# Convolutional FFN re-chunked from three passes to two 1024-column passes, with the first operand set built during the output-projection stage

A Trainium2 kernel in Tile, reviewed for correctness before it was run.

## The reference

~~~python
import math
import jax, jax.numpy as jnp
from jax import lax
import numpy as np
D_MODEL = 1024
BATCH = 1
SEQ = 2048
DEPTH = 1
CHUNK = 64
Q_BLOCK = 2 * CHUNK
N_META = 16
HEAD_DIM = 64
SB_HEADS = 8
SB_WIDTH = SB_HEADS * HEAD_DIM
LRU_WIDTH = D_MODEL - SB_WIDTH
LRU_BLOCKS = 8
LRU_BLOCK_DIM = LRU_WIDTH // LRU_BLOCKS
LRU_C = 8.0
LRU_CONV = 4
D_FF = 2816
FFN_CONV = 3
IN_COLS = 3 * SB_WIDTH + 2 * LRU_WIDTH
EPS = 1e-6
kernel_name = "hymba_stickbreak_rglru_convffn"
def rmsnorm(x, g):
    xf = x.astype(jnp.float32)
    y = xf * lax.rsqrt(jnp.mean(xf * xf, axis=-1, keepdims=True) + EPS)
    return (y * g.astype(jnp.float32)).astype(x.dtype)
def causal_dwconv(x, w, b):
    k_w = w.shape[0]
    c = x.shape[-1]
    out = lax.conv_general_dilated(
        x, w[:, None, :].astype(x.dtype), window_strides=(1,), padding=[(k_w - 1, 0)],
        dimension_numbers=("NWC", "WIO", "NWC"), feature_group_count=c)
    return out + b.astype(x.dtype)
def stick_breaking(q, k, v):
    t_len = q.shape[2]
    scale = HEAD_DIM ** -0.5
    outs = []
    for blk in range(t_len // Q_BLOCK):
        q0 = blk * Q_BLOCK
        k_end = q0 + Q_BLOCK
        qb = q[:, :, q0:k_end]
        kb = k[:, :, :k_end]
        vb = v[:, :, :k_end]
        z = jnp.einsum("bhqd,bhkd->bhqk", qb, kb) * scale
        t_pos = q0 + jnp.arange(Q_BLOCK)[:, None]
        s_pos = jnp.arange(k_end)[None, :]
        mask = s_pos < t_pos
        log_keep = jnp.where(mask, jax.nn.log_sigmoid(-z), 0.0)
        after = lax.cumsum(log_keep, axis=3, reverse=True) - log_keep
        w = jnp.where(mask, jnp.exp(jax.nn.log_sigmoid(z) + after), 0.0)
        outs.append(jnp.einsum("bhqk,bhkd->bhqd", w, vb))
    return jnp.concatenate(outs, axis=2)
def rg_lru(xr, r, i, lam):
    log_a = -LRU_C * r * jax.nn.softplus(-lam.astype(jnp.float32))
    a = jnp.exp(log_a)
    b = jnp.sqrt(-jnp.expm1(2.0 * log_a)) * (i * xr)
    def combine(left, right):
        a1, b1 = left
        a2, b2 = right
        return a1 * a2, a2 * b1 + b2
    _, h = lax.associative_scan(combine, (a, b), axis=1)
    return h
def setup_inputs(seed: int = 0) -> dict:
    key = jax.random.key(seed)
    ks = jax.random.split(key, 24)
    f32 = jnp.float32
    def nrm(k, shape, scale):
        return jax.random.normal(k, shape, f32) * scale
    a8 = jax.random.uniform(ks[12], (DEPTH, LRU_WIDTH), f32, 0.9, 0.999)
    a_base = a8 ** (1.0 / LRU_C)
    lru_lambda = jnp.log(a_base) - jnp.log1p(-a_base)
    return {
        "x": nrm(ks[0], (BATCH, SEQ, D_MODEL), 1.0),
        "meta_tokens": nrm(ks[1], (N_META, D_MODEL), 1.0),
        "norm1_g": 1.0 + nrm(ks[2], (DEPTH, D_MODEL), 0.01),
        "w_in": nrm(ks[3], (DEPTH, D_MODEL, IN_COLS), D_MODEL ** -0.5),
        "q_norm_g": 1.0 + nrm(ks[4], (DEPTH, HEAD_DIM), 0.01),
        "k_norm_g": 1.0 + nrm(ks[5], (DEPTH, HEAD_DIM), 0.01),
        "conv_w": nrm(ks[6], (DEPTH, LRU_CONV, LRU_WIDTH), LRU_CONV ** -0.5),
        "conv_b": nrm(ks[7], (DEPTH, LRU_WIDTH), 0.01),
        "w_rg_a": nrm(ks[8], (DEPTH, LRU_BLOCKS, LRU_BLOCK_DIM, LRU_BLOCK_DIM), LRU_BLOCK_DIM ** -0.5),
        "b_rg_a": nrm(ks[9], (DEPTH, LRU_WIDTH), 0.01),
        "w_rg_i": nrm(ks[10], (DEPTH, LRU_BLOCKS, LRU_BLOCK_DIM, LRU_BLOCK_DIM), LRU_BLOCK_DIM ** -0.5),
        "b_rg_i": nrm(ks[11], (DEPTH, LRU_WIDTH), 0.01),
        "lru_lambda": lru_lambda,
        "w_out": nrm(ks[13], (DEPTH, D_MODEL, D_MODEL), D_MODEL ** -0.5),
        "norm2_g": 1.0 + nrm(ks[14], (DEPTH, D_MODEL), 0.01),
        "w_ffn_in": nrm(ks[15], (DEPTH, D_MODEL, 2 * D_FF), D_MODEL ** -0.5),
        "ffn_conv_w": nrm(ks[16], (DEPTH, FFN_CONV, 2 * D_FF), FFN_CONV ** -0.5),
        "ffn_conv_b": nrm(ks[17], (DEPTH, 2 * D_FF), 0.01),
        "w_ffn_out": nrm(ks[18], (DEPTH, D_FF, D_MODEL), D_FF ** -0.5),
    }
def reference(x, meta_tokens, norm1_g, w_in, q_norm_g, k_norm_g, conv_w, conv_b,
              w_rg_a, b_rg_a, w_rg_i, b_rg_i, lru_lambda, w_out, norm2_g,
              w_ffn_in, ffn_conv_w, ffn_conv_b, w_ffn_out):
    bsz, seq, d = x.shape
    total = seq + N_META
    t_pad = -(-total // Q_BLOCK) * Q_BLOCK
    meta = jnp.broadcast_to(meta_tokens[None].astype(x.dtype), (bsz, N_META, d))
    pad = jnp.zeros((bsz, t_pad - total, d), x.dtype)
    h = jnp.concatenate([meta, x, pad], axis=1)
    t_len = t_pad
    def to_heads(t):
        return t.reshape(bsz, t_len, SB_HEADS, HEAD_DIM).transpose(0, 2, 1, 3)
    for layer in range(DEPTH):
        hn = rmsnorm(h, norm1_g[layer])
        proj = hn @ w_in[layer]
        q, k, v, xr, yg = jnp.split(
            proj, [SB_WIDTH, 2 * SB_WIDTH, 3 * SB_WIDTH, 3 * SB_WIDTH + LRU_WIDTH], axis=-1)
        qh = rmsnorm(to_heads(q), q_norm_g[layer]).astype(jnp.float32)
        kh = rmsnorm(to_heads(k), k_norm_g[layer]).astype(jnp.float32)
        vh = to_heads(v).astype(jnp.float32)
        o_sb = stick_breaking(qh, kh, vh).transpose(0, 2, 1, 3).reshape(bsz, t_len, SB_WIDTH)
        xc = causal_dwconv(xr, conv_w[layer], conv_b[layer]).astype(jnp.float32)
        xblk = xc.reshape(bsz, t_len, LRU_BLOCKS, LRU_BLOCK_DIM)
        r_gate = jax.nn.sigmoid(
            jnp.einsum("btnc,ncd->btnd", xblk, w_rg_a[layer].astype(jnp.float32)).reshape(bsz, t_len, LRU_WIDTH)
            + b_rg_a[layer].astype(jnp.float32))
        i_gate = jax.nn.sigmoid(
            jnp.einsum("btnc,ncd->btnd", xblk, w_rg_i[layer].astype(jnp.float32)).reshape(bsz, t_len, LRU_WIDTH)
            + b_rg_i[layer].astype(jnp.float32))
        h_lru = rg_lru(xc, r_gate, i_gate, lru_lambda[layer])
        o_lru = jax.nn.gelu(yg.astype(jnp.float32), approximate=True) * h_lru
        mixed = jnp.concatenate([o_sb, o_lru], axis=-1).astype(h.dtype)
        h = h + mixed @ w_out[layer]
        hn2 = rmsnorm(h, norm2_g[layer])
        ug = causal_dwconv(hn2 @ w_ffn_in[layer], ffn_conv_w[layer], ffn_conv_b[layer])
        u, g = jnp.split(ug, [D_FF], axis=-1)
        h = h + (jax.nn.silu(g) * u) @ w_ffn_out[layer]
    return h[:, N_META:N_META + seq]
_drawn_inputs = setup_inputs
def setup_inputs(seed=0):
    import zlib
    import numpy as np
    out = dict(_drawn_inputs(seed))
    spreads = {}
    factors = {'norm1_g': 8.0,
     'q_norm_g': 51.186,
     'k_norm_g': 45.778,
     'b_rg_a': 47.665,
     'b_rg_i': 37.288,
     'norm2_g': 41.292,
     'ffn_conv_b': 40.565,
     'conv_b': 7.113}
    for name, (base, spread) in spreads.items():
        noise = np.random.default_rng([zlib.crc32(name.encode()), seed]).standard_normal(out[name].shape)
        drawn = base * np.exp(spread * noise) if base else spread * noise
        out[name] = __import__('jax').numpy.asarray(drawn.astype(out[name].dtype))
    for name, factor in factors.items():
        out[name] = (out[name] * factor).astype(out[name].dtype)
    return out
~~~

## The kernel before

This version passed the check below.

Parts that the change does not touch are left out, as marked.

~~~python
from contextlib import ExitStack
import concourse.bass as bass
import concourse.tile as tile
from concourse import mybir
from concourse._compat import with_exitstack
from concourse.masks import make_identity
F32 = mybir.dt.float32
F32R = mybir.dt.float32r
BF16 = mybir.dt.bfloat16
AF = mybir.ActivationFunctionType
ALU = mybir.AluOpType
AX = mybir.AxisListType
PSUM = bass.MemoryType.PSUM
P = 128
META = 16
SEQ = 2048
T = META + SEQ
D = 1024
KD = D // P
HEADS = 8
HD = 64
NT = SEQ // P
DFF = 2816
KF = DFF // P
EPS = 1e-6
LRU_C = 8.0
NH = 342
CW = 2 * NH
GELU_C = 0.7978845608028654
NEG = -1e30
def f(ap):
    return ap.bitcast(F32)
def chunks_of(n):
    k = -(-n // 512)
# ... lines 35 to 42 left out
def hymba_block(
    ctx: ExitStack,
    tc: tile.TileContext,
    x, meta, g1, w_in, gq, gk, conv_w, conv_b, w_a, b_a, w_i, b_i, lam,
    w_out, g2, w_f, fconv_w, fconv_b, w_fo, out,
):
# ... lines 49 to 52 left out
    def pool(stack, name, bufs=1, side=None, space=None):
        kw = {"reuse_waits": "tile"}
        if side is not None:
            kw["side"] = side
        if space is not None:
            kw["space"] = space
        return stack.enter_context(tc.tile_pool(name=name, bufs=bufs, **kw))
    dram = ctx.enter_context(tc.tile_pool(name="dram", bufs=1, space=bass.MemoryType.DRAM))
    qd = [dram.tile([2, P, T], F32, name=f"qd{j}") for j in range(4)]
    kd = [dram.tile([2, P, T], F32, name=f"kd{j}") for j in range(4)]
    vd = [dram.tile([1 + T, 2, HD], F32, name=f"vd{j}") for j in range(4)]
    od = {g: dram.tile([2, 4, P, META if g < 0 else 2 * P], F32, name=f"od{g + 1}") for g in range(-1, NT // 2)}
    old = dram.tile([4, P, T], F32, name="old")
    hres = dram.tile([SEQ, D], F32, name="hres")
    hnT = dram.tile([P, KD, 3 * CW], F32, name="hnT")
    pd = dram.tile([KF, P, SEQ], F32, name="pd")
    const = pool(ctx, "const", 1)
    ident = const.tile([P, P], F32, name="ident")
    make_identity(nc, ident)
    mhalf = const.tile([P, 4], F32, name="mhalf")
    nc.gpsimd.memset(mhalf, -0.5)
    def split_pool(h, l, src):
        nc.gpsimd.tensor_scalar(h, src, 1.0, 0.0, op0=ALU.mult, op1=ALU.add)
        nc.gpsimd.tensor_tensor(l, src, f(h), op=ALU.subtract)
    def transpose(dst, src):
        n = src.shape[0]
        nc.tensor.transpose(dst, src, ident[:n, :n])
    def mm_meta(ps, sM, mH, mL, first, last):
        if last:
            nc.tensor.matmul(ps[:META], lhsT=sM[:, 0], rhs=mL, start=False, stop=False)
        nc.tensor.matmul(ps[:3 * META], lhsT=sM.rearrange("p a t -> p (a t)"), rhs=mH, start=first, stop=last)
        if not last:
            nc.tensor.matmul(ps[:META], lhsT=sM[:, 0], rhs=mL, start=False, stop=False)
    def mm3(ps, sH, sL, mH, mL, first, last):
        nc.tensor.matmul(ps, lhsT=sH, rhs=mH, start=first, stop=False)
        nc.tensor.matmul(ps, lhsT=sH, rhs=mL, start=False, stop=False)
        nc.tensor.matmul(ps, lhsT=sL, rhs=mH, start=False, stop=last)
    heads = {}
    hb_stack = ExitStack()
    def load_head(hd, hb):
        j, hh = hd // 2, hd % 2
        rows = slice(hh * HD, hh * HD + HD)
        K2 = hb.tile([P, T], F32R, name="K2", tag="K2")
        dv = hb.tile([P, NT + 1, 2, HD], F32R, name="dv", tag="dv")
        nc.gpsimd.memset(f(dv[:, NT]), 0.0)
        cuts = [0, 4, 8, NT]
        for s0, s1 in zip(cuts, cuts[1:]):
            c0 = s0 * P + (META if s0 else 0)
            c1 = s1 * P + META
            for e in range(2):
                nc.sync.dma_start(f(K2[e * HD:(e + 1) * HD, c0:c1]), kd[j][e, rows, c0:c1])
            va = hb.tile([P, 9, HD], F32, name="va", tag="va")
            vb = hb.tile([P, 9, HD], F32, name="vb", tag="vb")
            m = s1 - s0
            for v, o in ((va, 1), (vb, 0)):
                nc.sync.dma_start(v[:, :m], vd[j][o + s0 * P:o + s1 * P, hh].rearrange("(s p) d -> p s d", p=P))
                if s1 == NT:
                    nc.sync.dma_start(v[:META, m], vd[j][o + NT * P:o + T, hh])
            parts = [(P, u, u + 4) for u in range(0, m, 4)] + ([(META, m, m + 1)] if s1 == NT else [])
            for n, u0, u1 in parts:
                nc.gpsimd.tensor_tensor(vb[:n, u0:u1], vb[:n, u0:u1], va[:n, u0:u1], op=ALU.subtract)
                split_pool(dv[:n, s0 + u0:s0 + u1, 0], dv[:n, s0 + u0:s0 + u1, 1], vb[:n, u0:u1])
        vl = hb.tile([NT + 1, HD], F32, name="vl", tag="vl")
        nc.sync.dma_start(vl[0:1], vd[j][META:META + 1, hh])
        nc.sync.dma_start(vl[1:], vd[j][META + P:1 + T:P, hh])
        vlT = hb.tile([P, NT + 1], F32, name="vlT", tag="vlT")
        nc.gpsimd.memset(vlT[HD:], 0.0)
        return j, rows, K2, dv, vlT, vl
    ps_mv = ExitStack()
    ps_tu = ExitStack()
    ptu = pool(ps_tu, "psTU", 2, side="right", space=PSUM)
    pmv = pool(ps_mv, "psMV", 1, space=PSUM)
    nbank = [0]
    def acc_bank():
        return pmv.tile([P, 512], F32, name="m", tag="m", bufs=3)
    def lru_bank():
        nbank[0] += 1
        if nbank[0] % 4 == 0:
            return pmv.tile([P, 512], F32, name="v", tag="v")
        return acc_bank()
    def tu_bank():
        nbank[0] += 1
        c = "tu"[nbank[0] % 2]
        return ptu.tile([P, 512], F32, name=c, tag=c)
    a1 = pool(hb_stack, "a1", 1, side="right")
    with ExitStack() as A:
        hp = pool(A, "hnT", 1)
        hnH = hp.tile([P, KD, T], F32R, name="hnH")
        hnL = hp.tile([P, KD, T], F32R, name="hnL")
        hnM = hp.tile([P, KD, 3, META], F32R, name="hnM")
# ... lines 143 to 146 left out
        def load_cut(src, n, fast):
            st = wp.tile([P, 3, P], F32, name="wst", tag="wst", bufs=4)
            nc.sync.dma_start(st[:, :n], src)
            h = wp.tile([P, 3, P], F32R, name="wh", tag="wh", bufs=10)
            l = wp.tile([P, 3, P], F32R, name="wl", tag="wl", bufs=10)
# ... lines 152 to 156 left out
            return h, l
        def load_qkv(j, fast=False):
            tiles = [load_cut(w_qkv[:, k, :, j * P:(j + 1) * P], 3, fast) for k in range(KD)]
            return [tuple(t.rearrange("p g c -> p (g c)") for t in hl) for hl in tiles]
# ... lines 161 to 171 left out
        def norm_tile(i, an, g1b):
            n, t0 = span(i)
            xt = an.tile([P, D], F32, name="xt", tag="xt")
# ... lines 175 to 177 left out
            junk = an.tile([P, D], BF16, name="junk", tag="junk", bufs=1)
            ssq = an.tile([P, 1], F32, name="ssq", tag="ssq", bufs=4)
            nc.scalar.activation(junk[:n], xt[:n], AF.Square, accum_out=ssq[:n])
            r = an.tile([P, 1], F32, name="rstd1", tag="rstd1", bufs=4)
# ... lines 182 to 195 left out
        def project(i, w, j):
            n, t0 = span(i)
            pq = (acc_bank() if j == 0 or i % 2 else tu_bank())[:, :384]
            qn = a1.tile([P, 256], F32, name="qn", tag="qn", bufs=2)
# ... lines 200 to 209 left out
            sq = a1.tile([P, 256], F32, name="sq", tag="sq")
            nc.scalar.activation(sq[:n], qk, AF.Square)
            ss = a1.tile([P, 4], F32, name="ss", tag="ss", bufs=2)
            nc.vector.tensor_reduce(ss[:n], sq[:n].rearrange("p (h d) -> p h d", d=HD), axis=AX.X, op=ALU.add)
            r = a1.tile([P, 4], F32, name="rs", tag="rs", bufs=2)
# ... lines 215 to 220 left out
            if i <= 1 or i % 4 == 1:
                vgrp["t"] = a1.tile([P, 4, 2, HD], F32, name="vt", tag="vt", bufs=2)
# ... lines 223 to 238 left out
        def turn(i, j, qn):
            n, t0 = span(i)
            if not grp:
                grp["t0"] = t0
                grp["pT"] = pmv.tile([P, 2, 256], F32, name="v", tag="v")
# ... lines 244 to 249 left out
            for s in range(2):
                hl = a1.tile([P, 2, 256], F32R, name="qk", tag="qk", bufs=2)
# ... lines 252 to 281 left out
        with ExitStack() as A1:
            an = pool(A1, "an", 2, side="right")
            g1b = an.tile([P, D], F32, name="g1b", bufs=1)
# ... lines 285 to 295 left out
            gG = const.tile([P, 1], F32, name="gG")
            gqk = const.tile([P, 2], F32, name="gqk")
# ... lines 298 to 302 left out
        with ExitStack() as A2:
            a2 = pool(A2, "a2", 1, side="right")
            NCH = 344
            SEG = 2 * NCH
            NS = T // SEG
            par = a2.tile([P, 4, 8], F32, name="par")
# ... lines 309 to 313 left out
            sp = a2.tile([P, 4], F32, name="sp")
            z1 = a2.tile([P, 4], F32, name="z1")
            z2 = a2.tile([P, 4], F32, name="z2")
            mx = a2.tile([P, 4], F32, name="mx")
# ... lines 318 to 331 left out
            spn = a2.tile([P, 4], F32, name="spn")
            nc.vector.tensor_scalar(spn, sp, -LRU_C, None, op0=ALU.mult)
            nc.vector.tensor_scalar(sp, sp, 0.5 * LRU_C, None, op0=ALU.mult)
            def load_gates(m):
                row = []
                for nm, wg in (("a", w_a), ("i", w_i)):
                    bd = wp.tile([P, 3, P], F32, name="wst", tag="wst", bufs=4)[:, 0]
# ... lines 339 to 341 left out
                    h = a2.tile([P, P], F32R, name=f"gw{nm}H", tag=f"gw{nm}H", bufs=1)
                    l = a2.tile([P, P], F32R, name=f"gw{nm}L", tag=f"gw{nm}L", bufs=1)
# ... lines 344 to 346 left out
            def lru_in(m, s, w, gw, halo):
                pm = par[:, m, :]
                xr = a2.tile([P, 3 + SEG], F32, name="xr", tag="xr", bufs=1)
# ... lines 350 to 360 left out
            def lru_gate(m, s, w):
                gy = a2.tile([P, SEG], F32, name="gy", tag="gy", bufs=2)
# ... lines 363 to 368 left out
                y2 = a2.tile([P, SEG], F32, name="y2", tag="y2")
                nc.scalar.activation(y2, gy, AF.Square)
                nc.vector.tensor_scalar(y2, y2, 0.044715, 1.0, op0=ALU.mult, op1=ALU.add)
                nc.gpsimd.tensor_tensor(y2, y2, gy, op=ALU.mult)
                nc.scalar.activation(y2, y2, AF.Sigmoid, scale=2 * GELU_C)
                nc.vector.tensor_tensor(gy, y2, gy, op=ALU.mult)
                return gy
            def lru_conv(m, s, xr):
                pm = par[:, m, :]
                xc = a2.tile([P, SEG], F32, name="xc", tag="xc", bufs=2)
                nc.vector.tensor_scalar(xc, xr[:, 3:3 + SEG], pm[:, 3:4], pm[:, 4:5], op0=ALU.mult, op1=ALU.add)
                for c in (2, 1, 0):
                    nc.vector.scalar_tensor_tensor(xc, xr[:, c:c + SEG], pm[:, c:c + 1], xc, op0=ALU.mult, op1=ALU.add)
                xcH = a2.tile([P, SEG], F32R, name="xcH", tag="xcH")
                xcL = a2.tile([P, SEG], F32R, name="xcL", tag="xcL")
                split_pool(xcH, xcL, xc)
                halo = a2.tile([P, 3], F32, name="halo", tag="halo", bufs=2)
                nc.vector.tensor_copy(halo, xr[:, SEG:SEG + 3])
                return halo, (xc, xcH, xcL)
            def lru_rest(m, s, gw, gy, conv, prev_h):
# ... lines 389 to 391 left out
                for gi in (1, 0):
                    gt = a2.tile([P, SEG], F32, name=f"gt{gi}", tag=f"gt{gi}")
                    for c in range(2):
                        pg = tu_bank()[:, :NCH]
                        sl = slice(c * NCH, (c + 1) * NCH)
                        mm3(pg, gw[gi][0], gw[gi][1], xcH[:, sl], xcL[:, sl], True, True)
                        nc.scalar.activation(gt[:, sl], pg, AF.Sigmoid, bias=pm[:, 5 + gi:6 + gi])
                    gates[gi] = gt
                r, ig = gates[0], gates[1]
                nc.gpsimd.tensor_tensor(ig, ig, xc, op=ALU.mult)
                a0 = a2.tile([P, SEG], F32, name="a0", tag="y2")
                a = r
                nc.scalar.activation(a0, r, AF.Exp, scale=spn[:, m:m + 1])
                nc.scalar.activation(r, r, AF.Tanh, scale=sp[:, m:m + 1])
                nc.scalar.activation(xc, r, AF.Sqrt)
                nc.vector.scalar_tensor_tensor(r, a0, 1.0, r, op0=ALU.add, op1=ALU.mult)
                nc.vector.tensor_tensor(r, r, a0, op=ALU.add)
                nc.vector.scalar_tensor_tensor(a, r, 2.0, a0, op0=ALU.subtract, op1=ALU.mult, reverse0=True)
                nc.vector.scalar_tensor_tensor(xc, a0, 1.0, xc, op0=ALU.add, op1=ALU.mult)
                nc.gpsimd.tensor_tensor(ig, ig, xc, op=ALU.mult)
                nc.vector.tensor_tensor_scan(
                    a, a, ig, initial=0.0 if s == 0 else prev_h,
                    op0=ALU.mult, op1=ALU.add)
                end = a2.tile([P, 1], F32, name="end", tag="end", bufs=2)
                nc.vector.tensor_copy(end, a[:, SEG - 1:SEG])
# ... lines 417 to 421 left out
            for m in range(4):
                gw = load_gates(m)
                for s in range(NS):
# ... lines 425 to 430 left out
                    if s == NS - 2:
                        wn = load_lru(m + 1) if m < 3 else load_qkv(1, fast=True)
                w = wn
            prev_h = lru_rest(*late, prev_h)
        hbE = pool(hb_stack, "hbE", 1, side="right")
        hq = pool(hb_stack, "hq", 1, side="right")
        def before(j, i):
            if j == 2 and i == 0:
                heads[0] = load_head(0, hbE)
        qkv_run([1, 2, 3], w, before, None, A.close)
    fp = pool(ctx, "fw", 1)
    fw = fp.tile([P, 4, 2 * KF], F32, name="fw")
    mM = fp.tile([P, KD, 3, META], F32R, name="mM")
    nc.gpsimd.memset(f(mM), 0.0)
    mB = [fp.tile([P, KD, P], F32R, name=f"mB{a}") for a in range(2)]
    wo_stack = ExitStack()
    wop = pool(wo_stack, "wo", 1)
    woH = wop.tile([P, KD, D], F32R, name="woH")
    woL = wop.tile([P, KD, D], F32R, name="woL")
    def mix(mH, mL, src, t0, n):
        g, c0 = (-1, 0) if t0 < META else divmod(t0 - META, 2 * P)
        for a, d in enumerate((od[g][0, :, :, c0:c0 + n], od[g][1, :, :, c0:c0 + n], old[:, :, t0:t0 + n])):
            nc.sync.dma_start(src[a], d.rearrange("k p t -> p k t"))
        nc.vector.tensor_tensor(src[0], src[0], src[1], op=ALU.add)
        for ks, m in ((slice(0, 4), src[0]), (slice(4, 8), src[2])):
            nc.scalar.copy(mH[:, ks], m)
            nc.vector.tensor_tensor(mL[:, ks], m, f(mH[:, ks]), op=ALU.subtract)
    with ExitStack() as B:
        wl = pool(B, "wlow", 1)
        hbO = pool(B, "hbO", 1)
        wk = pool(B, "wk", 1)
        mask = wk.tile([P, 512], BF16, name="mask")
        nc.gpsimd.memset(mask[:, :512 - P], 0.0)
        nc.gpsimd.memset(mask[:, 512 - P:], 1.0)
        nc.gpsimd.affine_select(
            out=mask[:, 512 - P:], in_=mask[:, 512 - P:], pattern=[[1, P]], compare_op=ALU.is_ge,
            fill=0.0, base=0, channel_multiplier=-1,
        )
        G = 2
        LOW = META + 8 * P
        def load_q(head, t0, n):
            j, rows = head[:2]
            q2 = hq.tile([P, 2, G * P], F32R, name="q2", tag="q2", bufs=4)
            for e in range(2):
                nc.sync.dma_start(f(q2[e * HD:(e + 1) * HD, :, :n]), qd[j][:, rows, t0:t0 + n].rearrange("s d t -> d s t"))
            return q2
        def products_of(head, i, q2, qc):
            K2 = head[2]
            rn, t0 = (META, 0) if i < 0 else (P, META + i * P)
            n = t0 + rn
            low = n <= LOW
            kp = (wl if low else wk).tile([P, (LOW if low else T) + 112], F32, name="kp", tag="kp", bufs=4)
            if i >= 0:
                nc.gpsimd.memset(kp[:, n:n + 112], 0.0)
            sizes = chunks_of(n)
            hi = n
            for ci, sz in enumerate(sizes):
                c0 = hi - sz if ci == 0 else c0 - sz
                zt = acc_bank()
                nc.tensor.matmul(zt[:rn, :sz], lhsT=q2[:, 0, qc:qc + rn], rhs=K2[:, c0:c0 + sz], start=True, stop=False)
                nc.tensor.matmul(zt[:rn, :sz], lhsT=q2[:, 1, qc:qc + rn], rhs=K2[:, c0:c0 + sz], start=False, stop=True)
                nc.scalar.activation(kp[:rn, c0:c0 + sz], zt[:rn, :sz], AF.Sigmoid, scale=-0.125)
                if ci % 2 and c0:
                    continue
                rev = kp[:rn, c0:hi][:, ::-1]
                if hi == n:
                    m0 = 512 - P + rn - sz
                    nc.vector.tensor_tensor_scan(rev, rev, mask[:rn, m0:m0 + sz][:, ::-1], initial=1.0, op0=ALU.mult, op1=ALU.max)
                else:
                    nc.vector.tensor_tensor_scan(rev, rev, rev, initial=kp[:rn, hi:hi + 1], op0=ALU.mult, op1=ALU.bypass)
                hi = c0
            return kp
        def evac(h, l, src):
            nc.scalar.copy(h, src)
            nc.vector.tensor_tensor(l, src, f(h), op=ALU.subtract)
        def store_o(head, av, i0, t0, m):
            j, rows, vlT = head[0], head[1], head[4]
            ov = a1.tile([P, G * P], F32, name="qn", tag="qn", bufs=2)
            for c in range(0, m, P):
                e = min(c + P, m)
                b = i0 + 1 + c // P
                nc.scalar.activation(ov[:, c:e], av[:, c:e], AF.Identity, bias=vlT[:, b:b + 1])
            for a in range(2):
                nc.sync.dma_start(od[i0 // G][a, j, rows, :m], ov[a * HD:(a + 1) * HD, :m])
        nflush = [0]
        def flush(head, av, pend, cols, pt, nj):
            dv = head[3]
            nflush[0] += 1
            if nflush[0] % 2:
                tH = a1.tile([P, 2, 256], F32R, name="qk", tag="qk", bufs=2).rearrange("p a t -> p (a t)")
            else:
                tH = wk.tile([P, 512], F32R, name="tH", tag="tH", bufs=2)
            tL = wk.tile([P, 512], F32R, name="tL", tag="tL", bufs=4)
# ... lines 524 to 530 left out
        def outputs_of(head, g, kps):
            if g < 0:
                pt = tu_bank()
                transpose(pt[:META, :META], kps[0][:META, :META])
                av = pmv.tile([P, 2, 256], F32, name="v", tag="v")[:, 0]
# ... lines 536 to 539 left out
            av = pmv.tile([P, 2, 256], F32, name="v", tag="v")[:, 0]
            nj = i0 + G + 1
            pend, cols = [], 0
            pt = tu_bank()
            for s in range(nj):
                first = max(0, s - 1 - i0)
                nn = (G - first) * P
                if cols + nn > 512:
                    flush(head, av, pend, cols, pt, nj)
                    pt = tu_bank()
                    pend, cols = [], 0
                for b in range(first, G):
                    c = cols + (b - first) * P
                    transpose(pt[:, c:c + P], kps[b][:, s * P:(s + 1) * P])
                pend.append((s, first * P, P, cols, nn))
                cols += nn
            flush(head, av, pend, cols, pt, nj)
            store_o(head, av, i0, META + i0 * P, G * P)
        def make_products(head, g):
# ... lines 559 to 562 left out
        def staging():
            return a1.tile([P, 4, 2, HD], F32, name="vt", tag="vt", bufs=2).rearrange("p a b d -> p (a b d)")
        def finish_head(head):
            vlT, vl = head[4:]
            pt = tu_bank()
            transpose(pt[:HD, :NT + 1], vl)
            nc.vector.tensor_copy(vlT[:HD], pt[:HD, :NT + 1])
        units = [(hd, g) for hd in range(HEADS) for g in (3, 7, -1, 0, 6, 1, 5, 2, 4)]
        late = []
        seen = set()
        for n, (hd, g) in enumerate(units):
            if hd not in heads:
                heads[hd] = load_head(hd, (hbE, hbO)[hd % 2])
            if hd not in seen:
                seen.add(hd)
                finish_head(heads[hd])
            if late:
                outputs_of(*late.pop(0))
            kps = make_products(heads[hd], g)
            late.append((heads[hd], g, kps))
            k = n - (len(units) - 2 * KD)
            if n == 6:
                fr = staging()[:2 * KF].rearrange("p (c m) -> p c m", c=4)
                nc.sync.dma_start(fr[:, :3], fconv_w[0].rearrange("c (m p) -> m c p", p=P))
                nc.sync.dma_start(fr[:, 3], fconv_b[0].rearrange("(m p) -> m p", p=P))
                for c in range(4):
                    pt = tu_bank()
                    transpose(pt[:, :2 * KF], fr[:, c])
                    nc.vector.tensor_copy(fw[:, c], pt[:, :2 * KF])
            if k >= 0 and k % 2 == 0:
                k //= 2
                for e in range(2):
                    es = slice(e * 512, (e + 1) * 512)
                    st = staging()
                    nc.sync.dma_start(st, w_out[k * P:(k + 1) * P, es])
                    split_pool(woH[:, k, es], woL[:, k, es], st)
        tabs = [staging(), staging(), wl.tile([P, LOW + 112], F32, name="kp", tag="kp", bufs=4)[:, :512]]
        mix(mM[:, :, 0], mM[:, :, 2], [t[:, :4 * META].rearrange("p (k t) -> p k t", k=4) for t in tabs], 0, META)
        mix(mB[0], mB[1], [t.rearrange("p (k t) -> p k t", k=4) for t in tabs], META, P)
        for l in late:
            outputs_of(*l)
    hb_stack.close()
    ps_mv.close()
    with ExitStack() as CD:
        up = pool(CD, "up", 1, side="right")
        edge = up.tile([P, 2 * KF, 2], F32, name="edge")
        with ExitStack() as C:
            C.enter_context(ps_tu)
            psu = pool(C, "psU", 2, space=PSUM)
            cp = pool(C, "cp", 2)
            mA = [cp.tile([P, KD, P], F32R, name=f"mA{a}", bufs=1) for a in range(2)]
            zero = cp.tile([P, KD, 2], F32, name="zero", bufs=1)
            nc.gpsimd.memset(zero, 0.0)
            nc.sync.dma_start(hnT[:, :, 2 + SEQ:], zero)
            def mixed(i):
                src = [cp.tile([P, 4, P], F32, name=f"m{a}", tag=f"m{a}", bufs=1) for a in range(3)]
                mix(*(mA, mB)[i % 2], src, META + (i - 1) * P, P)
            def token_tile(i, mH, mL, g2b):
                n = META if i == 0 else P
                ht = cp.tile([P, D], F32, name="ht", tag="ht", bufs=3)
                hg = cp.tile([P, D], F32, name="hg", tag="hg", bufs=1)
                nc.sync.dma_start(ht[:n], meta if i == 0 else x[(i - 1) * P:i * P, :])
                if i == 0:
                    nc.sync.dma_start(g2b, g2[0:1, :].to_broadcast([P, D]))
                for e in range(2):
                    po = psu.tile([P, 512], F32, name=f"pu{e}", tag=f"pu{e}")
                    es = slice(e * 512, (e + 1) * 512)
                    for k in range(KD):
                        if i == 0:
                            mm_meta(po, mH[:, k], woH[:, k, es], woL[:, k, es], k == 0, k == KD - 1)
                        else:
                            mm3(po, mH[:, k], mL[:, k], woH[:, k, es], woL[:, k, es], k == 0, k == KD - 1)
                    if i == 0:
                        nc.scalar.copy(hg[:n, es], po[2 * META:3 * META])
                        nc.vector.tensor_tensor(ht[:n, es], hg[:n, es], ht[:n, es], op=ALU.add)
                    nc.vector.tensor_tensor(ht[:n, es], po[:n], ht[:n, es], op=ALU.add)
                if i > 0:
                    nc.sync.dma_start(hres[(i - 1) * P:i * P, :], ht)
                ssq = cp.tile([P, 1], F32, name="ssq2", tag="ssq2", bufs=4)
                nc.scalar.activation(hg[:n], ht[:n], AF.Square, accum_out=ssq[:n])
                r = cp.tile([P, 1], F32, name="rstd2", tag="rstd2", bufs=4)
                nc.gpsimd.tensor_scalar(r[:n], ssq[:n], 1.0 / D, EPS, op0=ALU.mult, op1=ALU.add)
                nc.gpsimd.tensor_tensor(r[:n], r[:n], mhalf[:n, :1], op=ALU.pow)
                nc.vector.scalar_tensor_tensor(hg[:n], ht[:n], r[:n], g2b[:n], op0=ALU.mult, op1=ALU.mult)
                return hg
            def turn2(i, hg):
                n = META if i == 0 else P
                sT = cp.tile([P, KD, P], F32, name="sT", tag="sT", bufs=2)
                for g in range(2):
                    pt = tu_bank().rearrange("p (k t) -> p k t", t=P)
                    for kk in range(4):
                        k = 4 * g + kk
                        transpose(pt[:, kk, :n], hg[:n, k * P:(k + 1) * P])
                    dst = sT[:, 4 * g:4 * g + 4, :n]
                    if g == 0:
                        nc.scalar.copy(dst, pt[:, :, :n])
                    else:
                        nc.vector.tensor_copy(dst, pt[:, :, :n])
                if i == 0:
                    nc.sync.dma_start(hnT[:, :, 0:2], sT[:, :, META - 2:META])
                else:
                    nc.sync.dma_start(hnT[:, :, 2 + (i - 1) * P:2 + i * P], sT)
            late = None
            for i in range(NT + 1):
                if 0 < i < NT:
                    mixed(i + 1)
                if i == 0:
                    g2b = cp.tile([P, D], F32, name="g2b", bufs=1)
                hg = token_tile(i, *((mA, mB)[i % 2] if i else (mM, None)), g2b)
                if late:
                    turn2(*late)
                late = (i, hg)
            turn2(*late)
        wo_stack.close()
        with ExitStack() as Dx:
            ps = pool(Dx, "psD", 8, space=PSUM)
            dp = pool(Dx, "dp", 2)
            B11, B21, B22, T1, T2, T3, T4, B12 = range(8)
            def bank():
                return ps.tile([P, 512], F32, name="bk", tag="bk")
            def split(h, l, src, low):
                nc.scalar.copy(h, src)
                low.tensor_tensor(l, src, f(h), op=ALU.subtract)
            def build(ch):
                mats = []
                for kk in range(4):
                    bt = dp.tile([P, 8, NH], F32, name="bt", tag="bt", bufs=1)
                    for n, a, h in ((B11, 0, 0), (B12, 0, 1), (B21, 1, 0), (B22, 1, 1)):
                        c0 = ch * CW + h * NH
                        nc.sync.dma_start(bt[:, n], hnT[:, kk + 4 * a, c0:c0 + NH])
                    for o, a, b in ((T1, B12, B11), (T3, B22, B12), (T2, B22, T1), (T4, B21, T2)):
                        nc.vector.tensor_tensor(bt[:, o], bt[:, a], bt[:, b], op=ALU.subtract)
                    H = up.tile([P, 7, NH], F32R, name=f"bH{kk}", tag=f"bH{kk}")
                    L = up.tile([P, 7, NH], F32R, name=f"bL{kk}", tag=f"bL{kk}")
                    split(H, L, bt[:, :7], nc.vector)
                    mats.append((H, L))
                return mats
            def weights(jf):
                wu, wg = [dp.tile([P, KD, P], F32, name="wst", tag="wst", bufs=4) for e in range(2)]
                for e, w in ((0, wu), (1, wg)):
                    m = e * KF + jf
                    nc.sync.dma_start(w, w_f[:, m * P:(m + 1) * P].rearrange("(k p) c -> p k c", p=P))
                a11, a12, a21, a22 = wu[:, :4], wu[:, 4:], wg[:, :4], wg[:, 4:]
                ss = dp.tile([P, 3, 4, P], F32, name="ss", tag="ss", bufs=1)
                s1, s2, s4, s3 = ss[:, 0], ss[:, 1], ss[:, 2], a21
                nc.vector.tensor_tensor(s1, a21, a22, op=ALU.add)
                nc.vector.tensor_tensor(s2, s1, a11, op=ALU.subtract)
                nc.vector.tensor_tensor(s4, a12, s2, op=ALU.subtract)
                nc.vector.tensor_tensor(s3, a11, a21, op=ALU.subtract)
                out = []
                for src in (a11, s1, s2, s4, s3, a12, a22):
                    wt = dp.tile([P, 2, 4, P], F32R, name="wt", tag="wt", bufs=9)
                    split(wt[:, 0], wt[:, 1], src, nc.gpsimd)
                    out.append(wt)
                return out
            def product(ps_, wt, mats, b, first):
                for k in range(4):
                    H, L = mats[k][0][:, b], mats[k][1][:, b]
                    for n_, (s, m) in enumerate(((wt[:, 0, k], H), (wt[:, 0, k], L), (wt[:, 1, k], H))):
                        nc.tensor.matmul(
                            ps_, lhsT=s, rhs=m, start=first and k == 0 and n_ == 0, stop=k == 3 and n_ == 2,
                            skip_group_check=True)
            def ffn_in(jf, ch, mats):
                a11, s1, s2, s4, s3, a12, a22 = weights(jf)
                w = CW if ch < 2 else CW - 2
                v = 2 if ch == 0 else 0
                cu, cg = [dp.tile([P, 2 + CW], F32, name=f"c{e}", tag=f"c{e}") for e in range(2)]
                left, right = slice(2, 2 + NH), slice(2 + NH, 2 + CW)
                def snap(ps_, name):
                    t = dp.tile([P, NH], F32, name=name, tag=name)
                    nc.scalar.copy(t, ps_)
                    return t
                X, V, Y = [bank()[:, :NH] for _ in range(3)]
                product(X, a11, mats, B11, True)
                p1 = snap(X, "p1")
                product(V, s1, mats, T1, True)
                p5 = snap(V, "p5")
                product(X, s2, mats, T2, False)
                u2 = snap(X, "u2")
                product(V, s4, mats, B22, False)
                nc.vector.tensor_tensor(cu[:, right], V, u2, op=ALU.add)
                product(X, s3, mats, T3, False)
                u3 = snap(X, "u3")
                product(Y, a12, mats, B21, True)
                nc.vector.tensor_tensor(cu[:, left], Y, p1, op=ALU.add)
                product(X, a22, mats, T4, False)
                nc.scalar.copy(cg[:, left], X)
                nc.gpsimd.tensor_tensor(cg[:, right], u3, p5, op=ALU.add)
                uv = []
                for e, c_ in enumerate((cu, cg)):
                    m = e * KF + jf
                    if ch > 0:
                        nc.gpsimd.tensor_copy(c_[:, :2], edge[:, m])
                    if ch < 2:
                        nc.gpsimd.tensor_copy(edge[:, m], c_[:, CW:])
                    pf = fw[:, :, m]
                    t = dp.tile([P, CW], F32, name=f"t{e}", tag=f"t{e}")
                    nc.scalar.activation(t[:, v:w], c_[:, v + 2:w + 2], AF.Identity, bias=pf[:, 3:4], scale=pf[:, 2:3])
                    for c in (1, 0):
                        nc.vector.scalar_tensor_tensor(
                            t[:, v:w], c_[:, v + c:w + c], pf[:, c:c + 1], t[:, v:w], op0=ALU.mult, op1=ALU.add)
                    uv.append(t)
                u, g = uv
                nc.scalar.activation(g[:, v:w], g[:, v:w], AF.Silu)
                nc.vector.tensor_tensor(u[:, v:w], u[:, v:w], g[:, v:w], op=ALU.mult)
                t0 = ch * CW - 2
                nc.sync.dma_start(pd[jf][:, t0 + v:t0 + w], u[:, v:w])
            def ffn_out(q):
                acc = [[bank() for e in range(2)] for i in range(4)]
                for jf in range(KF):
                    st = dp.tile([P, KD, P], F32, name="wst", tag="wst", bufs=4).rearrange("p k c -> p (k c)")
                    nc.sync.dma_start(st, w_fo[jf * P:(jf + 1) * P, :])
                    oH, oL, pp = [dp.tile([P, 2, 4, P], F32R, name="wt", tag="wt", bufs=9) for _ in range(3)]
                    oH, oL = [t.rearrange("p a k c -> p (a k c)") for t in (oH, oL)]
                    split(oH, oL, st, nc.gpsimd)
                    pt = dp.tile([P, CW], F32, name="t0", tag="t0")[:, :512]
                    nc.sync.dma_start(pt, pd[jf][:, q * 512:(q + 1) * 512])
                    pH, pL = pp[:, 0].rearrange("p k c -> p (k c)"), pp[:, 1].rearrange("p k c -> p (k c)")
                    split(pH, pL, pt, nc.vector)
                    for i in range(4):
                        for e in range(2):
                            es, ts = slice(e * 512, (e + 1) * 512), slice(i * P, (i + 1) * P)
                            mm3(acc[i][e], pH[:, ts], pL[:, ts], oH[:, es], oL[:, es], jf == 0, jf == KF - 1)
                for i in range(4):
                    r0 = q * 512 + i * P
                    h = dp.tile([P, D], F32, name="h", tag="h")
                    nc.sync.dma_start(h, hres[r0:r0 + P, :])
                    for e in range(2):
                        es = slice(e * 512, (e + 1) * 512)
                        nc.vector.tensor_tensor(h[:, es], acc[i][e], h[:, es], op=ALU.add)
                    nc.sync.dma_start(out[r0:r0 + P, :], h)
            for ch in range(3):
                mats = build(ch)
                for jf in range(KF):
                    ffn_in(jf, ch, mats)
                for q in ((0,), (1,), (2, 3))[ch]:
                    ffn_out(q)
_INS = ["x", "meta_tokens", "norm1_g", "w_in", "q_norm_g", "k_norm_g", "conv_w", "conv_b",
        "w_rg_a", "b_rg_a", "w_rg_i", "b_rg_i", "lru_lambda", "w_out", "norm2_g",
        "w_ffn_in", "ffn_conv_w", "ffn_conv_b", "w_ffn_out"]
def kernel(**inputs):
    import numpy as _np
    import concourse.bacc as _bacc
    from concourse.bass_utils import run_bass_kernel_spmd as _run
    nc = _bacc.Bacc("TRN2", target_bir_lowering=False, num_devices=1)
    arrays, args = {}, []
    for name in _INS:
        a = _np.ascontiguousarray(inputs[name])
        arrays[f"in_{name}_dram"] = a
        args.append(nc.dram_tensor(f"in_{name}_dram", a.shape, mybir.dt.from_np(a.dtype), kind="ExternalInput").ap())
    args.append(nc.dram_tensor("out_0_dram", (1, SEQ, D), F32, kind="ExternalOutput").ap())
    with tile.TileContext(nc, schedule_with_timeline_sim=True) as tc:
        hymba_block(tc, *args)
    r = _run(nc, [arrays], core_ids=[0])
    return r.results[0]["out_0_dram"]
~~~

## The change

The FFN input product now runs in two phases of 1024 tokens, each made of two 512-column chunks, so each weight block is loaded, combined and split twice instead of three times. The first chunk carries four meta columns in front, which supply the convolution halo; the second phase takes its halo from a saved edge. Chunk 0's split operands are built while the output projection is still running. Scratch tiles are shared and the mixing buffers are released early to pay for a second operand set.

~~~diff
--- before.py
+++ after.py
@@ -23,10 +23,11 @@
 DFF = 2816
 KF = DFF // P
 EPS = 1e-6
 LRU_C = 8.0
-NH = 342
-CW = 2 * NH
+HALO = 4
+CHW = 512
+PHW = 2 * CHW
 GELU_C = 0.7978845608028654
 NEG = -1e30
 def f(ap):
     return ap.bitcast(F32)
@@ -63,9 +64,9 @@
     vd = [dram.tile([1 + T, 2, HD], F32, name=f"vd{j}") for j in range(4)]
     od = {g: dram.tile([2, 4, P, META if g < 0 else 2 * P], F32, name=f"od{g + 1}") for g in range(-1, NT // 2)}
     old = dram.tile([4, P, T], F32, name="old")
     hres = dram.tile([SEQ, D], F32, name="hres")
-    hnT = dram.tile([P, KD, 3 * CW], F32, name="hnT")
+    hnT = dram.tile([P, KD, T], F32, name="hnT")
     pd = dram.tile([KF, P, SEQ], F32, name="pd")
     const = pool(ctx, "const", 1)
     ident = const.tile([P, P], F32, name="ident")
     make_identity(nc, ident)
@@ -439,12 +440,13 @@
                 heads[0] = load_head(0, hbE)
         qkv_run([1, 2, 3], w, before, None, A.close)
     fp = pool(ctx, "fw", 1)
     fw = fp.tile([P, 4, 2 * KF], F32, name="fw")
-    mM = fp.tile([P, KD, 3, META], F32R, name="mM")
+    wo_stack = ExitStack()
+    mxp = pool(wo_stack, "mx", 1)
+    mM = mxp.tile([P, KD, 3, META], F32R, name="mM")
     nc.gpsimd.memset(f(mM), 0.0)
-    mB = [fp.tile([P, KD, P], F32R, name=f"mB{a}") for a in range(2)]
-    wo_stack = ExitStack()
+    mB = [mxp.tile([P, KD, P], F32R, name=f"mB{a}") for a in range(2)]
     wop = pool(wo_stack, "wo", 1)
     woH = wop.tile([P, KD, D], F32R, name="woH")
     woL = wop.tile([P, KD, D], F32R, name="woL")
     def mix(mH, mL, src, t0, n):
@@ -602,19 +604,38 @@
         for l in late:
             outputs_of(*l)
     hb_stack.close()
     ps_mv.close()
+    B11, B21, B22, T1, T2, T3, T4, B12 = range(8)
+    def split(h, l, src, low):
+        nc.scalar.copy(h, src)
+        low.tensor_tensor(l, src, f(h), op=ALU.subtract)
+    def half_of(ch):
+        return (META - HALO, (CHW + HALO) // 2) if ch == 0 else (META + ch * CHW, CHW // 2)
+    def build(ch, kk, mp, tmp):
+        c0, nh = half_of(ch)
+        b0, b1 = tmp()
+        bt = [t[:, c * nh:(c + 1) * nh] for t in (b0, b1) for c in range(4)]
+        for n, a, h in ((B11, 0, 0), (B12, 0, 1), (B21, 1, 0), (B22, 1, 1)):
+            nc.sync.dma_start(bt[n], hnT[:, kk + 4 * a, c0 + h * nh:c0 + (h + 1) * nh])
+        for o, a, b in ((T1, B12, B11), (T3, B22, B12), (T2, B22, T1), (T4, B21, T2)):
+            nc.vector.tensor_tensor(bt[o], bt[a], bt[b], op=ALU.subtract)
+        H = mp.tile([P, 7, (CHW + HALO) // 2], F32R, name=f"bH{ch % 2}{kk}", tag=f"bH{kk}")[:, :, :nh]
+        L = mp.tile([P, 7, (CHW + HALO) // 2], F32R, name=f"bL{ch % 2}{kk}", tag=f"bL{kk}")[:, :, :nh]
+        for d0, d1, t, m in ((0, 4, b0, 4), (4, 7, b1, 3)):
+            split(H[:, d0:d1], L[:, d0:d1], t[:, :m * nh].rearrange("p (m t) -> p m t", m=m), nc.vector)
+        return H, L
     with ExitStack() as CD:
         up = pool(CD, "up", 1, side="right")
         edge = up.tile([P, 2 * KF, 2], F32, name="edge")
+        mats = [[], []]
         with ExitStack() as C:
             C.enter_context(ps_tu)
             psu = pool(C, "psU", 2, space=PSUM)
             cp = pool(C, "cp", 2)
             mA = [cp.tile([P, KD, P], F32R, name=f"mA{a}", bufs=1) for a in range(2)]
-            zero = cp.tile([P, KD, 2], F32, name="zero", bufs=1)
-            nc.gpsimd.memset(zero, 0.0)
-            nc.sync.dma_start(hnT[:, :, 2 + SEQ:], zero)
+            def ctmp():
+                return [cp.tile([P, 2 * (CHW + HALO)], F32, name=f"bt{a}", tag=f"bt{a}", bufs=1) for a in range(2)]
             def mixed(i):
                 src = [cp.tile([P, 4, P], F32, name=f"m{a}", tag=f"m{a}", bufs=1) for a in range(3)]
                 mix(*(mA, mB)[i % 2], src, META + (i - 1) * P, P)
             def token_tile(i, mH, mL, g2b):
@@ -658,11 +679,11 @@
                         nc.scalar.copy(dst, pt[:, :, :n])
                     else:
                         nc.vector.tensor_copy(dst, pt[:, :, :n])
                 if i == 0:
-                    nc.sync.dma_start(hnT[:, :, 0:2], sT[:, :, META - 2:META])
+                    nc.sync.dma_start(hnT[:, :, META - HALO:META], sT[:, :, META - HALO:META])
                 else:
-                    nc.sync.dma_start(hnT[:, :, 2 + (i - 1) * P:2 + i * P], sT)
+                    nc.sync.dma_start(hnT[:, :, META + (i - 1) * P:META + i * P], sT)
             late = None
             for i in range(NT + 1):
                 if 0 < i < NT:
                     mixed(i + 1)
@@ -671,33 +692,22 @@
                 hg = token_tile(i, *((mA, mB)[i % 2] if i else (mM, None)), g2b)
                 if late:
                     turn2(*late)
                 late = (i, hg)
+                if i in (8, 10, 12, 14):
+                    mats[0].append(build(0, i // 2 - 4, up, ctmp))
             turn2(*late)
         wo_stack.close()
         with ExitStack() as Dx:
+            up1 = pool(Dx, "up1", 1, side="right")
             ps = pool(Dx, "psD", 8, space=PSUM)
             dp = pool(Dx, "dp", 2)
-            B11, B21, B22, T1, T2, T3, T4, B12 = range(8)
             def bank():
                 return ps.tile([P, 512], F32, name="bk", tag="bk")
-            def split(h, l, src, low):
-                nc.scalar.copy(h, src)
-                low.tensor_tensor(l, src, f(h), op=ALU.subtract)
-            def build(ch):
-                mats = []
-                for kk in range(4):
-                    bt = dp.tile([P, 8, NH], F32, name="bt", tag="bt", bufs=1)
-                    for n, a, h in ((B11, 0, 0), (B12, 0, 1), (B21, 1, 0), (B22, 1, 1)):
-                        c0 = ch * CW + h * NH
-                        nc.sync.dma_start(bt[:, n], hnT[:, kk + 4 * a, c0:c0 + NH])
-                    for o, a, b in ((T1, B12, B11), (T3, B22, B12), (T2, B22, T1), (T4, B21, T2)):
-                        nc.vector.tensor_tensor(bt[:, o], bt[:, a], bt[:, b], op=ALU.subtract)
-                    H = up.tile([P, 7, NH], F32R, name=f"bH{kk}", tag=f"bH{kk}")
-                    L = up.tile([P, 7, NH], F32R, name=f"bL{kk}", tag=f"bL{kk}")
-                    split(H, L, bt[:, :7], nc.vector)
-                    mats.append((H, L))
-                return mats
+            def ctile(a):
+                return dp.tile([P, 2 * (CHW + HALO)], F32, name=f"c{a}", tag=f"c{a}")
+            def dtmp():
+                return [ctile(a) for a in range(2)]
             def weights(jf):
                 wu, wg = [dp.tile([P, KD, P], F32, name="wst", tag="wst", bufs=4) for e in range(2)]
                 for e, w in ((0, wu), (1, wg)):
                     m = e * KF + jf
@@ -714,69 +724,77 @@
                     wt = dp.tile([P, 2, 4, P], F32R, name="wt", tag="wt", bufs=9)
                     split(wt[:, 0], wt[:, 1], src, nc.gpsimd)
                     out.append(wt)
                 return out
-            def product(ps_, wt, mats, b, first):
+            def product(ps_, wt, mat, b, first):
                 for k in range(4):
-                    H, L = mats[k][0][:, b], mats[k][1][:, b]
+                    H, L = mat[k][0][:, b], mat[k][1][:, b]
                     for n_, (s, m) in enumerate(((wt[:, 0, k], H), (wt[:, 0, k], L), (wt[:, 1, k], H))):
                         nc.tensor.matmul(
                             ps_, lhsT=s, rhs=m, start=first and k == 0 and n_ == 0, stop=k == 3 and n_ == 2,
                             skip_group_check=True)
-            def ffn_in(jf, ch, mats):
+            def ffn_in(jf, ph):
                 a11, s1, s2, s4, s3, a12, a22 = weights(jf)
-                w = CW if ch < 2 else CW - 2
-                v = 2 if ch == 0 else 0
-                cu, cg = [dp.tile([P, 2 + CW], F32, name=f"c{e}", tag=f"c{e}") for e in range(2)]
-                left, right = slice(2, 2 + NH), slice(2 + NH, 2 + CW)
+                cu, cg = ctile(0), ctile(1)
+                sides = []
+                for c in range(2):
+                    nh = half_of(2 * ph + c)[1]
+                    x0 = 0 if ph + c == 0 else HALO + c * CHW
+                    sides.append((nh, slice(x0, x0 + nh), slice(x0 + nh, x0 + 2 * nh)))
+                X, V, Y = [[bank()[:, :sides[c][0]] for c in range(2)] for _ in range(3)]
+                def both(ps_, wt, b, first):
+                    for c in range(2):
+                        product(ps_[c], wt, mats[c], b, first)
                 def snap(ps_, name):
-                    t = dp.tile([P, NH], F32, name=name, tag=name)
-                    nc.scalar.copy(t, ps_)
-                    return t
-                X, V, Y = [bank()[:, :NH] for _ in range(3)]
-                product(X, a11, mats, B11, True)
+                    out = []
+                    for c in range(2):
+                        t = dp.tile([P, (CHW + HALO) // 2], F32, name=f"{name}{c}", tag=f"{name}{c}", bufs=1)
+                        nc.scalar.copy(t[:, :sides[c][0]], ps_[c])
+                        out.append(t[:, :sides[c][0]])
+                    return out
+                def plus(dst, s, ps_, sb):
+                    for c in range(2):
+                        nc.vector.tensor_tensor(dst[:, sides[c][s]], ps_[c], sb[c], op=ALU.add)
+                both(X, a11, B11, True)
                 p1 = snap(X, "p1")
-                product(V, s1, mats, T1, True)
+                both(V, s1, T1, True)
                 p5 = snap(V, "p5")
-                product(X, s2, mats, T2, False)
+                both(X, s2, T2, False)
                 u2 = snap(X, "u2")
-                product(V, s4, mats, B22, False)
-                nc.vector.tensor_tensor(cu[:, right], V, u2, op=ALU.add)
-                product(X, s3, mats, T3, False)
-                u3 = snap(X, "u3")
-                product(Y, a12, mats, B21, True)
-                nc.vector.tensor_tensor(cu[:, left], Y, p1, op=ALU.add)
-                product(X, a22, mats, T4, False)
-                nc.scalar.copy(cg[:, left], X)
-                nc.gpsimd.tensor_tensor(cg[:, right], u3, p5, op=ALU.add)
-                uv = []
+                both(V, s4, B22, False)
+                plus(cu, 2, V, u2)
+                both(X, s3, T3, False)
+                plus(cg, 2, X, p5)
+                both(Y, a12, B21, True)
+                plus(cu, 1, Y, p1)
+                both(X, a22, T4, False)
+                for c in range(2):
+                    nc.scalar.copy(cg[:, sides[c][1]], X[c])
+                uv = slice(HALO - 2, HALO - 2 + PHW)
                 for e, c_ in enumerate((cu, cg)):
                     m = e * KF + jf
-                    if ch > 0:
-                        nc.gpsimd.tensor_copy(c_[:, :2], edge[:, m])
-                    if ch < 2:
-                        nc.gpsimd.tensor_copy(edge[:, m], c_[:, CW:])
+                    if ph == 0:
+                        nc.gpsimd.tensor_copy(edge[:, m], c_[:, HALO + PHW - 2:HALO + PHW])
+                    else:
+                        nc.gpsimd.tensor_copy(c_[:, HALO - 2:HALO], edge[:, m])
                     pf = fw[:, :, m]
-                    t = dp.tile([P, CW], F32, name=f"t{e}", tag=f"t{e}")
-                    nc.scalar.activation(t[:, v:w], c_[:, v + 2:w + 2], AF.Identity, bias=pf[:, 3:4], scale=pf[:, 2:3])
-                    for c in (1, 0):
-                        nc.vector.scalar_tensor_tensor(
-                            t[:, v:w], c_[:, v + c:w + c], pf[:, c:c + 1], t[:, v:w], op0=ALU.mult, op1=ALU.add)
-                    uv.append(t)
-                u, g = uv
-                nc.scalar.activation(g[:, v:w], g[:, v:w], AF.Silu)
-                nc.vector.tensor_tensor(u[:, v:w], u[:, v:w], g[:, v:w], op=ALU.mult)
-                t0 = ch * CW - 2
-                nc.sync.dma_start(pd[jf][:, t0 + v:t0 + w], u[:, v:w])
+                    t = dp.tile([P, PHW], F32, name="t", tag="t")
+                    nc.scalar.activation(t, c_[:, HALO:HALO + PHW], AF.Identity, bias=pf[:, 3:4], scale=pf[:, 2:3])
+                    nc.vector.scalar_tensor_tensor(
+                        t, c_[:, HALO - 1:HALO - 1 + PHW], pf[:, 1:2], t, op0=ALU.mult, op1=ALU.add)
+                    nc.vector.scalar_tensor_tensor(c_[:, uv], c_[:, uv], pf[:, 0:1], t, op0=ALU.mult, op1=ALU.add)
+                nc.scalar.activation(cg[:, uv], cg[:, uv], AF.Silu)
+                nc.vector.tensor_tensor(cu[:, uv], cu[:, uv], cg[:, uv], op=ALU.mult)
+                nc.sync.dma_start(pd[jf][:, ph * PHW:(ph + 1) * PHW], cu[:, uv])
             def ffn_out(q):
                 acc = [[bank() for e in range(2)] for i in range(4)]
                 for jf in range(KF):
                     st = dp.tile([P, KD, P], F32, name="wst", tag="wst", bufs=4).rearrange("p k c -> p (k c)")
                     nc.sync.dma_start(st, w_fo[jf * P:(jf + 1) * P, :])
                     oH, oL, pp = [dp.tile([P, 2, 4, P], F32R, name="wt", tag="wt", bufs=9) for _ in range(3)]
                     oH, oL = [t.rearrange("p a k c -> p (a k c)") for t in (oH, oL)]
                     split(oH, oL, st, nc.gpsimd)
-                    pt = dp.tile([P, CW], F32, name="t0", tag="t0")[:, :512]
+                    pt = dp.tile([P, PHW], F32, name="t", tag="t")[:, :512]
                     nc.sync.dma_start(pt, pd[jf][:, q * 512:(q + 1) * 512])
                     pH, pL = pp[:, 0].rearrange("p k c -> p (k c)"), pp[:, 1].rearrange("p k c -> p (k c)")
                     split(pH, pL, pt, nc.vector)
                     for i in range(4):
@@ -784,20 +802,22 @@
                             es, ts = slice(e * 512, (e + 1) * 512), slice(i * P, (i + 1) * P)
                             mm3(acc[i][e], pH[:, ts], pL[:, ts], oH[:, es], oL[:, es], jf == 0, jf == KF - 1)
                 for i in range(4):
                     r0 = q * 512 + i * P
-                    h = dp.tile([P, D], F32, name="h", tag="h")
+                    h = ctile(i % 2)[:, :D]
                     nc.sync.dma_start(h, hres[r0:r0 + P, :])
                     for e in range(2):
                         es = slice(e * 512, (e + 1) * 512)
                         nc.vector.tensor_tensor(h[:, es], acc[i][e], h[:, es], op=ALU.add)
                     nc.sync.dma_start(out[r0:r0 + P, :], h)
-            for ch in range(3):
-                mats = build(ch)
+            for ph in range(2):
+                if ph:
+                    mats[0] = [build(2, kk, up, dtmp) for kk in range(4)]
+                mats[1] = [build(2 * ph + 1, kk, up1, dtmp) for kk in range(4)]
                 for jf in range(KF):
-                    ffn_in(jf, ch, mats)
-                for q in ((0,), (1,), (2, 3))[ch]:
-                    ffn_out(q)
+                    ffn_in(jf, ph)
+                for q in range(2):
+                    ffn_out(2 * ph + q)
 _INS = ["x", "meta_tokens", "norm1_g", "w_in", "q_norm_g", "k_norm_g", "conv_w", "conv_b",
         "w_rg_a", "b_rg_a", "w_rg_i", "b_rg_i", "lru_lambda", "w_out", "norm2_g",
         "w_ffn_in", "ffn_conv_w", "ffn_conv_b", "w_ffn_out"]
 def kernel(**inputs):
~~~

## The check

The check is the build for the chip, then a run in the instruction-level simulator with its race detector on. The run must end, and the outputs must be finite and agree with the reference within bounds. The ways it can end:

A. it passes
B. a data race: two accesses to the same memory (SBUF, PSUM or DRAM) that nothing orders, a PSUM bank conflict among them
C. a semaphore race: a wait that different increments can meet, or an increment or clear that is not ordered with a wait and can change what the wait sees
D. deadlock or hang: instructions wait on each other for ever, whether the build finds the cycle, the simulator stops, or the run times out
E. NaN or inf turns up in an output or on the way
F. wrong values: finite, but they differ from the reference by more than the check allows
G. a read of memory that was never written or still holds another tile's data, or an access out of bounds
H. the build refuses the kernel: no space, an operand or instruction that the hardware rules do not allow, or a check of the builder such as low-precision accumulation
I. the chip stops the program with an error

## The review, before the run

**Column bookkeeping.** This is the most rewritten part.
- `half_of` gives hnT ranges 12..528 (two halves of 258), 528..1040, 1040..1552 and 1552..2064. They tile 12..T with T = 2064.
- `turn2` writes 12..16 from the meta tile, then 128 columns per tile from 16 to 2064. Columns 0..12 are never written and never read.
- In phase 0, `sides` places 0:258, 258:516, 516:772 and 772:1028. In phase 1 it places 4:260, 260:516, 516:772 and 772:1028, with columns 2:4 filled from `edge`.
- The saved edge is `c_[:, 1026:1028]`, tokens 1038 and 1039. These are the two before phase 1's first token, 1040.
- The convolution reads offsets 4, 3 and 2 with taps 2, 1 and 0. The last tap writes 2:1026 in place at the same index it reads, so it leaves 1026:1028 alone.
- Unwritten columns (0:2 in phase 1, 1028:1032 always) are never read.

**Operand build.**
- Eight pieces of `nh` fit two 1032-column tiles (4 × 258 = 1032). `b0` holds B11, B21, B22, T1 and `b1` holds T2, T3, T4, B12.
- The splits of 4 and 3 therefore land in H indices 0..6 as `product` expects. With nh = 256, only `:nh` of each 258 row is written and read.

**Early build ordering.** `if i in (8, 10, 12, 14)` gives kk 0..3. Chunk 0 needs token tiles 0..4, and `turn2(4)` is emitted in iteration 5. The hnT reads follow their writes in code and are tracked.

**Product algebra.**
- `plus(cu, 2, V, u2)`, `plus(cg, 2, X, p5)` and `plus(cu, 1, Y, p1)` match the old right, right and left assignments.
- X is snapped or read before each further accumulation, as before. Taking u3 straight from PSUM is sound because the read precedes `both(X, a22, T4, False)`.

**PSUM.**
- Each `ffn_in` takes six of eight banks, first written X0, X1, V0, V1, Y0, Y1.
- Each accumulator has its own bank. The Trainium skill's page "PSUM — Partial Sum Buffer" says a starting matmul clears the whole bank's written-bits, so separate banks keep the two chunks independent. Outputs are at most 258 fp32.

**Slots.**
- In code order `ffn_in` keeps live at most seven of nine `wt`, two of four `wst`, and one each of `ss`, `c0`, `c1` and every single-buffered snapshot.
- `up` tags are rewritten for chunk 2 only after all phase 0 products. `up1` behaves the same for chunk 3.
- `ctile` serves `build`, `ffn_in` and `ffn_out` in turn, with two buffers per tag.
- Single-buffered `hg` looks tight, because `turn2(i-1)` follows `token_tile(i)`, but it is unchanged and the added build does not depend on it.

**SBUF space.** This deserves the least trust.
- Last stage: const about 0.6 KB, fw 0.7 KB, `up` about 58.2 KB, `up1` about 57.9 KB.
- `dp` is 16,384 + 6,144 + 36,864 + 16,512 + about 6,340 + 8,192, or about 90.4 KB.
- The total is about 207,800 bytes. The Trainium skill's page "SBUF — State Buffer" gives about 208 KiB usable, or 212,992 bytes.
- The unchanged attention stage already needs about 206.5 KB. The recurrent stage's visible tiles come to about 212.5 KB, and that version built.
- The projection stage shrinks: `up` loses about 19 KB, while `bt0` and `bt1` add 8 KB.

**Pool lifetimes.** `mM` and `mB` move into `wo_stack`. Their last use is in the projection loop, before `wo_stack.close()`. Pools close in last-in, first-out order on both sides.

**DRAM hand-off.** `pd` columns `ph * PHW` to `(ph + 1) * PHW` are written before `ffn_out(2 * ph + q)` reads its 512 columns. The q values 0,1 then 2,3 cover all rows.

**Numerics.** The three-term split and the seven-product scheme are unchanged; only the chunk boundaries move.

Chances: A 0.89, B 0.02, C 0.01, D 0.02, E 0.005, F 0.015, G 0.01, H 0.025, I 0.005.

Forecast: A

## The result

The version passed the check. It also gave the right result on a Trainium2 chip.

## An earlier try

An earlier version of this change was refused by the build:

~~~text
ValueError: Not enough space for pool "dp" with 88.3125 kb per partition, max_allocated=0 in MemoryType.SB. There was 83.71875 kb per partition left
  Pool allocated at kernel.py:60
  line 834, in kernel: hymba_block(tc, *args)
~~~

From that version to this one:

~~~diff
--- before.py
+++ after.py
@@ -435,22 +435,23 @@
             prev_h = lru_rest(*late, prev_h)
         hbE = pool(hb_stack, "hbE", 1, side="right")
         hq = pool(hb_stack, "hq", 1, side="right")
         def before(j, i):
             if j == 2 and i == 0:
                 heads[0] = load_head(0, hbE)
         qkv_run([1, 2, 3], w, before, None, A.close)
     fp = pool(ctx, "fw", 1)
     fw = fp.tile([P, 4, 2 * KF], F32, name="fw")
-    mM = fp.tile([P, KD, 3, META], F32R, name="mM")
+    wo_stack = ExitStack()
+    mxp = pool(wo_stack, "mx", 1)
+    mM = mxp.tile([P, KD, 3, META], F32R, name="mM")
     nc.gpsimd.memset(f(mM), 0.0)
-    mB = [fp.tile([P, KD, P], F32R, name=f"mB{a}") for a in range(2)]
-    wo_stack = ExitStack()
+    mB = [mxp.tile([P, KD, P], F32R, name=f"mB{a}") for a in range(2)]
     wop = pool(wo_stack, "wo", 1)
     woH = wop.tile([P, KD, D], F32R, name="woH")
     woL = wop.tile([P, KD, D], F32R, name="woL")
     def mix(mH, mL, src, t0, n):
         g, c0 = (-1, 0) if t0 < META else divmod(t0 - META, 2 * P)
         for a, d in enumerate((od[g][0, :, :, c0:c0 + n], od[g][1, :, :, c0:c0 + n], old[:, :, t0:t0 + n])):
             nc.sync.dma_start(src[a], d.rearrange("k p t -> p k t"))
         nc.vector.tensor_tensor(src[0], src[0], src[1], op=ALU.add)
         for ks, m in ((slice(0, 4), src[0]), (slice(4, 8), src[2])):
~~~

## Why

**SBUF space in the last stage decided the change.** The earlier try was refused there: `Not enough space for pool "dp" with 88.3125 kb per partition`, with 83.71875 kb left. The only difference shown between that try and this version is where `mM` and `mB` live.
- In `fp` they stay allocated to the end. They take 8·3·16·4 = 1,536 bytes plus 2·8·128·4 = 8,192 bytes, which is 9,728 bytes or 9.5 KiB.
- In `mxp`, on `wo_stack`, they are gone at `wo_stack.close()`, before `dp` opens. The space left becomes 83.71875 + 9.5 = 93.21875 KiB, so `dp` fits with about 4.9 KiB to spare.
- The size of `dp` follows from its tiles: 16,384 (`wst`) + 6,144 (`ss`) + 36,864 (`wt`) + 16,512 (`c0`, `c1`) + 6·1,056 (snapshots) + 8,192 (`t`) = 90,432 bytes, exactly 88.3125 KiB.
- Double-buffered snapshots instead of `bufs=1` would add 6,336 bytes, more than the margin, and the build would refuse again (not run).

The early release is legal because `mM` is last read in trip 0 and `mB` in the odd trips, both inside the projection loop that ends before the close.

**The halo columns.** `half_of` covers hnT columns 12 to 2064 without a gap. The writes cover the same range, from `hnT[:, :, META - HALO:META]` to the last token tile. The old layout read 2,052 columns of which tiles wrote 2,050, hence its zero fill; the new one ends at T and needs none. Starting chunk 0 at column 0 would read DRAM that was never written (not run).

**Early build.** Chunk 0 ends at column 528, which is where token tile 4 ends. `turn2` for that tile is emitted in trip 5, and the first build is in trip 8. A build emitted in trip 4 would precede the write of columns 400 to 528 in code, and Tile, which takes dependencies from code order, would not order it after (not run).

**Two chunks in PSUM.** `X, V, Y` are six separate banks. The Trainium skill's page "PSUM — Partial Sum Buffer" says a starting matmul clears the written-bits of its whole bank on the quadrants it writes. If two 256-column chunks shared a bank, the second chunk's start would clear the first's bits, and the first matmul of the first chunk's next product with `first` False would overwrite its partial sum instead of adding to it (not run).

**Convolution in place.** Tap 1 goes to `t`, and only tap 0 writes back: `c_[:, uv], c_[:, uv], pf[:, 0:1], t`, same index in and out. The edge copy reads 1026:1028, outside the written 2:1026. Phase 1 fills 2:4 from `edge` before the taps read it.

**Operand reuse.** `mats[0] = [build(2, kk, up, dtmp) ...]` replaces the list. The new tiles take the `up` slots only after phase 0's products, which precede them in code. Appending would have left `product` indexing the first four entries, which are chunk 0's operands and not chunk 2's (not run).

**Not settled.** The pass shows that the whole program ran without a reported race and within bounds. It does not test each ordering separately, and some lines are left out above. Whether the two-phase form is faster is not shown.

## On a chip

A simulator pass alone leaves open whether the hardware treats the PSUM written-bits, the in-place Vector operands and the reuse of released SBUF as modelled. Here a run on a Trainium2 chip also gave the right result, as reported above, so that is answered for the run made. Speed on the chip rests on nothing shown.

## The review in hindsight

The forecast was right, and the step that carried it was the byte count of the last stage. The review's "about 90.4 KB" for `dp` is 90,432 bytes, the 88.3125 kb of the refused earlier try, and it marked this as the place of least trust.

There is one omission. The review treated the move of `mM` and `mB` only under pool lifetimes, as a question of last use and closing order, and did not say that the fit depends on it. With their 9,728 bytes still in `fp`, its total of about 207,800 would have been about 217,500, above the limit it used.

That limit, 212,992 bytes from the skill page, may also have been slightly generous. The refusal's figures plus the visible tiles imply about 212,830, unless the left-out lines allocate the rest. The margin of about 5,000 bytes absorbs the difference.

The checks of columns, early build, banks and operand reuse were each closed by a line of code.

## What to carry to other kernels

When a change keeps a second copy of large operands alive, add up every open pool at the tightest stage in bytes, padding included, and compare with the usable space. For small tiles in a long-lived pool, ask when they are last read: here moving 9.5 KiB into a pool that closes earlier turned a refused build into one that fits. When chunk boundaries move, list written and read columns of the DRAM buffer side by side. When one accumulator becomes two, give each its own PSUM bank, since a starting matmul clears the written-bits of the whole bank on the quadrants it writes.
